# A change to a kernel

A Trainium2 kernel in raw Bass. Each change is traced through the code before it is run; then its result is given, and at the end why.

## The inputs

From the reference program:

~~~python
D_MODEL = 1024
BATCH = 1
SEQ = 2048
DEPTH = 1
HEAD_DIM = 64
MIX_WIDTH = D_MODEL
RWKV_WIDTH = MIX_WIDTH // 2
ATTN_WIDTH = MIX_WIDTH - RWKV_WIDTH
RWKV_HEADS = RWKV_WIDTH // HEAD_DIM
ATTN_Q_HEADS = ATTN_WIDTH // HEAD_DIM
ATTN_KV_HEADS = 2
ATTN_GROUP = ATTN_Q_HEADS // ATTN_KV_HEADS
DECAY_LORA = 64
ICLR_LORA = 64
GATE_LORA = 128
N_DIRS = 2
WINDOW = 128
BLOCK = 128
REL_BUCKETS = 32
REL_MAX_DIST = 128
D_FF = ((8 * D_MODEL // 3 + 127) // 128) * 128
CONV_WIDTH = 3
NORM_EPS = 1e-6
LNX_EPS = 64e-5
RWKV_SPLITS = [RWKV_WIDTH, 2 * RWKV_WIDTH, 3 * RWKV_WIDTH,
               3 * RWKV_WIDTH + DECAY_LORA, 3 * RWKV_WIDTH + DECAY_LORA + ICLR_LORA]
RWKV_COLS = 3 * RWKV_WIDTH + DECAY_LORA + ICLR_LORA + GATE_LORA
KV_COLS = ATTN_KV_HEADS * HEAD_DIM
ATTN_COLS = ATTN_WIDTH + 2 * KV_COLS
N_IN = RWKV_COLS + ATTN_COLS
kernel_name = "hybrid_rwkv7_swa_convglu_encoder"
_drawn_inputs = setup_inputs
def setup_inputs(seed: int = 0) -> dict:
    key = jax.random.key(seed)
    ks = jax.random.split(key, 26)
    L, C = DEPTH, RWKV_WIDTH
    nrm = lambda k, shape, s: jax.random.normal(k, shape, jnp.float32) * s
    return {
        "x": nrm(ks[0], (BATCH, SEQ, D_MODEL), 1.0),
        "g_mix": 1.0 + nrm(ks[1], (L, D_MODEL), 0.02),
        "w_in": nrm(ks[2], (L, D_MODEL, N_IN), D_MODEL ** -0.5),
        "mu_prev": jax.random.uniform(ks[3], (L, RWKV_COLS), jnp.float32, 0.0, 0.5),
        "mu_next": jax.random.uniform(ks[4], (L, RWKV_COLS), jnp.float32, 0.0, 0.5),
        "w0": jax.random.uniform(ks[5], (L, N_DIRS, C), jnp.float32, -6.5, -1.0),
        "w2": nrm(ks[6], (L, N_DIRS, DECAY_LORA, C), 0.1),
        "a0": nrm(ks[7], (L, N_DIRS, C), 0.3),
        "a2": nrm(ks[8], (L, N_DIRS, ICLR_LORA, C), 0.5 * ICLR_LORA ** -0.5),
        "g2": nrm(ks[9], (L, GATE_LORA, C), GATE_LORA ** -0.5),
        "k_k": 0.85 + nrm(ks[10], (L, C), 0.05),
        "k_a": 1.0 + nrm(ks[11], (L, C), 0.05),
        "r_k": nrm(ks[12], (L, RWKV_HEADS, HEAD_DIM), 0.1),
        "lnx_w": 1.0 + nrm(ks[13], (L, C), 0.02),
        "lnx_b": nrm(ks[14], (L, C), 0.01),
        "q_gain": 1.0 + nrm(ks[15], (L, HEAD_DIM), 0.02),
        "k_gain": 1.0 + nrm(ks[16], (L, HEAD_DIM), 0.02),
        "rel_bias": nrm(ks[17], (REL_BUCKETS, ATTN_Q_HEADS), 0.3),
        "sink": nrm(ks[18], (L, ATTN_Q_HEADS), 0.5),
        "w_out": nrm(ks[19], (L, MIX_WIDTH, D_MODEL), MIX_WIDTH ** -0.5),
        "g_ffn": 1.0 + nrm(ks[20], (L, D_MODEL), 0.02),
        "w_up": nrm(ks[21], (L, D_MODEL, 2 * D_FF), D_MODEL ** -0.5),
        "conv_w": nrm(ks[22], (L, CONV_WIDTH, 2 * D_FF), CONV_WIDTH ** -0.5),
        "conv_b": nrm(ks[23], (L, 2 * D_FF), 0.01),
        "w_down": nrm(ks[24], (L, D_FF, D_MODEL), D_FF ** -0.5),
    }
def setup_inputs(seed=0):
    import zlib
    import numpy as np
    out = dict(_drawn_inputs(seed))
    spreads = {}
    factors = {'g_mix': 3.504,
     'w2': 4.276,
     'lnx_w': 28.062,
     'lnx_b': 60.821,
     'q_gain': 8.0,
     'k_gain': 8.0,
     'rel_bias': 7.87,
     'sink': 8.0,
     'g_ffn': 12.647,
     'conv_b': 24.917}
    for name, (base, spread) in spreads.items():
        noise = np.random.default_rng([zlib.crc32(name.encode()), seed]).standard_normal(out[name].shape)
        drawn = base * np.exp(spread * noise) if base else spread * noise
        out[name] = __import__('jax').numpy.asarray(drawn.astype(out[name].dtype))
    for name, factor in factors.items():
        out[name] = (out[name] * factor).astype(out[name].dtype)
    return out
~~~

## The kernel

This version passes the check below. Parts that the changes do not touch are left out, as marked.

~~~python
from contextlib import ExitStack
import numpy as np
import concourse.bass as bass
from concourse import mybir
ALU = mybir.AluOpType
ACT = mybir.ActivationFunctionType
AX_X = mybir.AxisListType.X
F32 = mybir.dt.float32
F32R = mybir.dt.float32r
P = 128
T = 2048
DM = 1024
KD = DM // P
NT = 512
TN = T // NT
HD = 64
RW = 512
RU = RW // P
R_TILES = 14
AH = 8
L = 64
NCH = T // L
NB = T // P
FT = 22
EPS = 1e-6
LNX_EPS = 64e-5
KAPPA = float(np.exp(-0.5))
# ... lines 28 to 60 left out
def prime(eng, sems):
    for s in sems:
        eng.sem_inc(s, 1)
def product(pe, out, w_hi, w_lo, x_hi, x_lo, start, stop):
    pe.matmul(out, w_hi, x_hi, start=start, stop=False)
    pe.matmul(out, w_hi, x_lo, start=False, stop=False)
    return pe.matmul(out, w_lo, x_hi, start=False, stop=stop)
# ... lines 68 to 76 left out
        sb = lambda n, s, t=F32: ctx.enter_context(nc.sbuf_tensor("first_" + n, s, t))
        ps = lambda n, s: ctx.enter_context(nc.psum_tensor("first_" + n, s, F32))
        S = semaphores(nc, ctx, "first", [
            "const_in", "rb_in", "ones_set", "bias_row", "bias_copied", "bias_out", "gained"]
            + [f"x_in{k}" for k in range(KD)] + ["q_saved0", "q_saved1"]
            + ["x_squared", "x_summed", "x_rooted", "x_inverted", "scaled", "high", "low",
               "w_in0", "w_in1", "w_hi", "w_lo", "projected", "copied", "squared", "summed", "rooted", "inverted", "normed",
               "turned", "v_copied"])
        xt = sb("xt", [P, KD, NT])
        sq = sb("sq", [P, 2, NT])
        inv = sb("inv", [P, NT])
        w = sb("w", [P, 2, KD, P])
        w_hi = sb("w_hi", [P, 2, KD, P], F32R)
        w_lo = sb("w_lo", [P, 2, KD, P], F32R)
# ... lines 91 to 103 left out
        toks = lambda n: slice(n * NT, (n + 1) * NT)
        is_qk = lambda g: g >= 0 and g % MT < QK
        qk_count = lambda g: g // MT * QK + min(g % MT, QK)
        def done(eng, name, n):
            if n > 0:
                eng.wait_ge(S[name], n)
# ... lines 110 to 115 left out
                def load_x(n, ks):
                    for k in ks:
                        done(sp, "low", (n - 1) * KD + k + 1)
                        sp.dma_start(xt[:, k], K.d["xT"][:, k, toks(n)]).then_inc(S[f"x_in{k}"], 16)
# ... lines 120 to 204 left out
                def high(n, ks):
                    for k in ks:
                        done(act, "scaled", n * KD + k + 1)
                        nc.scalar.activation(K.h_hi[:, k, toks(n)], xt[:, k], ACT.Copy,
                                             scale=K.vec("g_mix", k)).then_inc(S["high"], 1)
                def split(g):
                    done(act, f"w_in{g % 2}", 16 * (g // 2 + 1))
                    done(act, "projected", g - 1)
                    nc.scalar.copy(w_hi[:, g % 2], w[:, g % 2]).then_inc(S["w_hi"], 1)
# ... lines 214 to 267 left out
                def split(g):
                    done(pool, "w_hi", g + 1)
                    tt(w_lo[:, g % 2], w[:, g % 2], w_hi[:, g % 2].bitcast(F32), ALU.subtract).then_inc(
                        S["w_lo"], 1)
# ... lines 272 to 284 left out
                def low(n, ks):
                    for k in ks:
                        done(dve, "high", n * KD + k + 1)
                        nc.vector.scalar_tensor_tensor(
                            out=K.h_lo[:, k, toks(n)], in0=xt[:, k], scalar=K.vec("g_mix", k),
                            in1=K.h_hi[:, k, toks(n)].bitcast(F32), op0=ALU.mult,
                            op1=ALU.subtract).then_inc(S["low"], 1)
# ... lines 292 to 330 left out
        sb = lambda n, s: ctx.enter_context(nc.sbuf_tensor("attention_" + n, s, F32))
        ps = lambda n, s: ctx.enter_context(nc.psum_tensor("attention_" + n, s, F32))
        S = semaphores(nc, ctx, "attention", [
            "bias_in", "q_in0", "q_in1", "q_zeroed", "sink_set", "end_sink", "scored", "biased", "exped", "inverted",
            "scaled_pool", "scaled_dve", "turned", "copied_even", "copied_odd", "weighed", "out_copied",
            "out_saved0", "out_saved1"])
# ... lines 337 to 341 left out
        least, den, inv = (sb(n, [P, 2, AH]) for n in ("least", "den", "inv"))
# ... lines 343 to 351 left out
        def done(eng, name, n):
            if n > 0:
                eng.wait_ge(S[name], n)
# ... lines 355 to 372 left out
                def load(b):
                    done(sp, "scored", (b - 1) * AH)
                    for j in range(2):
                        rows = slice(HD * j, HD * j + HD)
                        sp.dma_start(q[rows, b % 2, HH * j:HH * j + HH],
                                     K.q_dram[rows, :, b * P:(b + 1) * P]).then_inc(S[f"q_in{b % 2}"], 16)
# ... lines 379 to 451 left out
                def copy(i, b, h):
                    if i % 2 == 0:
                        copy_turned(act, nc.scalar.copy, i, b, "copied_even")
# ... lines 455 to 495 left out
                def copy(i, b, h):
                    if i % 2:
                        copy_turned(dve, nc.vector.tensor_copy, i, b, "copied_odd")
# ... lines 499 to 503 left out
def rwkv_project_block(nc, K):
    RKV = 3 * RU
    with ExitStack() as ctx:
        sb = lambda n, s, t=F32: ctx.enter_context(nc.sbuf_tensor("rwkv_project_" + n, s, t))
        S = semaphores(nc, ctx, "rwkv_project", ["padded", "keep_a", "keep_set", "w_in", "w_hi", "w_lo"]
                       + [f"{n}{b}" for b in range(2)
                          for n in ("projected", "copied", "mixed0", "mixed1", "mixed2", "stored")]
                       + ["lora_copied", "lora_in", "w0_in"])
        w = sb("w", [P, KD, P])
        w_hi = sb("w_hi", [P, 2, KD, P], F32R)
        w_lo = sb("w_lo", [P, 2, KD, P], F32R)
# ... lines 515 to 517 left out
        p_proj = ctx.enter_context(nc.psum_tensor("p_rwkv", [P, 2, TN, NT], F32))
# ... lines 519 to 524 left out
                def load(m):
                    sp.dma_start(w[:, :, :].rearrange("p k c -> p (k c)"),
                                 w_dram[:, bass.ds(m, 1), :]).then_inc(S["w_in"], 16)
# ... lines 528 to 563 left out
                def split(m, b):
                    act.wait_ge(S["w_in"], m * 16 + 16)
                    nc.scalar.copy(w_hi[:, b], w[:, :, :]).then_inc(S["w_hi"], 1)
# ... lines 567 to 599 left out
                def split(m, b):
                    dve.wait_ge(S["w_hi"], m + 1)
                    nc.vector.tensor_tensor(w_lo[:, b], w[:, :, :], w_hi[:, b].bitcast(F32),
                                            ALU.subtract).then_inc(S["w_lo"], 1)
# ... lines 604 to 631 left out
def gates_block(nc, K):
# ... lines 633 to 636 left out
    with ExitStack() as ctx:
        sb = lambda n, s: ctx.enter_context(nc.sbuf_tensor("gates_" + n, s, F32))
        ps = lambda n, s: ctx.enter_context(nc.psum_tensor("gates_" + n, s, F32))
        S = semaphores(nc, ctx, "gates", [
            "tok_lora", "iclr_lora", "ss", "csum", "sig", "iclr", "sq", "log", "inv", "row", "kk", "b1",
            "ones", "less", "csum_out", "keep", "kd", "kn", "w_in", "k_in0", "k_in1", "saved0", "saved1"])
# ... lines 643 to 648 left out
        inv = sb("inv", [P, RU, NT])
        iclr = sb("iclr", [P, 3, NT])
        keep = sb("keep", [P, 2, NT])
        sig = sb("sig", [P, 2, RW])
# ... lines 653 to 660 left out
        def done(eng, name, n):
            if n > 0:
                eng.wait_ge(S[name], n)
# ... lines 664 to 666 left out
        with nc.Block() as block:
# ... lines 668 to 671 left out
                def load(n):
                    sp.dma_start(keys[:, n % 2].rearrange("p c m t -> p c (m t)"),
                                 src[:, n * CN:(n + 1) * CN, RU * L:2 * RU * L]).then_inc(
                        S[f"k_in{n % 2}"], 16)
# ... lines 676 to 698 left out
            def _(pe):
# ... lines 700 to 705 left out
                def running(g, n, i, d, t):
                    done(pe, "sig", g + 1)
                    done(pe, "csum_out", g - 1)
                    for u in range(RU):
                        mm = pe.matmul(p_csum[:, g % 2, u], sig[:, g % 2, u * P:(u + 1) * P], tri[:, d],
# ... lines 711 to 826 left out
def recurrence_block(nc, K):
    LAG = 8
# ... lines 829 to 831 left out
    BL = 32
    PARTS = (0.31, 0.62, 0.93, 1.0)
    SLOTS = range(-LAG - 1, NCH)
# ... lines 835 to 837 left out
    with ExitStack() as ctx:
        def sb(n, *s):
            return [ctx.enter_context(nc.sbuf_tensor(f"rec_{n}{d}", [P, *s], F32)) for d in range(2)]
        def one(n, *s):
            return ctx.enter_context(nc.sbuf_tensor("rec_" + n, [P, *s], F32))
        S = {}
        for n in ("in_even", "in_odd", "v_even", "v_odd", "y_even", "y_odd", "raw_even", "raw_odd", "kept_even",
# ... lines 845 to 848 left out
            S[n] = [ctx.enter_context(nc.semaphore(f"rec_{n}{d}")) for d in range(2)]
# ... lines 850 to 856 stand in the diff
        bt = sb("b", RING, RU, L)
# ... lines 858 to 862 left out
        toks = sb("toks", RU, 2, L)
# ... lines 864 to 871 left out
        low = sb("low", RU, L)
# ... lines 873 to 894 left out
        def done(eng, name, d, n):
            if n > 0:
                eng.wait_ge(S[name][d], n)
# ... lines 898 to 902 left out
        def solve(eng, ops, g, i):
# ... lines 904 to 912 left out
            for b in range(BL - 1):
# ... lines 914 to 917 left out
                product = part[:, 0:n * (b + 1)].rearrange("p (a c) -> p a c", c=b + 1)
# ... lines 919 to 925 left out
        with nc.Block() as block:
            @block.sync
            def _(sp):
                gat_dram = K.gates.rearrange("c p m t -> p c (m t)")
                rkv_dram = K.rkv.rearrange("c p m t -> p c (m t)")
                def load(f):
                    for d in DIRS:
                        done(sp, "ar", d, f - 1)
                        done(sp, "b", d, f - 1)
                        done(sp, "k", d, f - 1)
                        at = at_chunk(f, d)
                        sp.dma_start(inp[d][:, f % 2, 0:4 * RU].rearrange("p m t -> p (m t)"),
                                     gat_dram[:, at, FIRST[d] * RU * L:(FIRST[d] + 4) * RU * L]).then_inc(
                            S[parity("in", f)][d], 16)
                        sp.dma_start(inp[d][:, f % 2, 4 * RU:].rearrange("p m t -> p (m t)"),
                                     rkv_dram[:, at, 0:RU * L]).then_inc(S[parity("in", f)][d], 16)
# ... lines 942 to 1105 left out
            def _(act):
# ... lines 1107 to 1161 left out
                for c in SLOTS:
                    now, ahead, front, after = live(c), live(c + 1), live(c + LAG), live(c + LAG + 1)
# ... lines 1164 to 1176 left out
            def _(pool):
                tt = nc.gpsimd.tensor_tensor
# ... lines 1179 to 1191 left out
            def _(dve):
                tt = nc.vector.tensor_tensor
# ... lines 1194 to 1266 left out
                def merge(m, d):
                    done(dve, "corner", d, m + 1)
                    right = slice(BL, L) if d == 0 else slice(0, BL)
                    tt(Z[d][:, :, right], bank[d][1][:, :, 0:BL], Z[d][:, :, right], ALU.add).then_inc(
                        S["merged"][d], 1)
                for c in SLOTS:
                    now, ahead, front = live(c), live(c + 1), live(c + LAG)
# ... lines 1274 to 1289 left out
                    if ahead:
                        for d in DIRS:
# ... lines 1292 to 1298 stand in the diff
    EARLY = 6
    LATE = 2
    SLOTS = TN * KD
    with ExitStack() as ctx:
        sb = lambda n, s, t=F32: ctx.enter_context(nc.sbuf_tensor("mix_" + n, s, t))
        ps = lambda n, s: ctx.enter_context(nc.psum_tensor("mix_" + n, s, F32))
        S = semaphores(nc, ctx, "mix", [
            "g2_in", "w_in0", "w_in1", "w_hi", "w_lo", "y_in", "k_in", "v_in", "a_in", "x_in0", "x_in1", "x_in2",
# ... lines 1307 to 1313 stand in the diff
        hi = sb("hi", [P, KD, NT], F32R)
        lo = sb("lo", [P, KD, NT], F32R)
        attn = sb("attn", [P, RU, NT])
        y = sb("y", [P, 2, CN, RU, L])
        key, rv = [mix_keys(K, d) for d in range(2)], K.rv
        g2 = sb("g2", [P, RW])
        sq = sb("sq", [P, 2, NT])
# ... lines 1321 to 1327 stand in the diff
        by_chunk = lambda ap: ap.rearrange("p (c t) -> p c t", t=L)
        flat = lambda ap: ap.rearrange("p c m t -> p c (m t)")
        ORDER = list(range(RU, KD)) + list(range(RU))
        slots = range(-EARLY - 1, SLOTS)
# ... lines 1332 to 1337 stand in the diff
        def stage(at, body):
# ... lines 1339 to 1342 left out
        with nc.Block() as block:
            @block.sync
            def _(sp):
                def load_w(m):
                    done(sp, "w_lo", m - 1)
                    sp.dma_start(w[:, m % 2], K.d["w_out"][m]).then_inc(S[f"w_in{m % 2}"], 16)
# ... lines 1349 to 1359 left out
                def load_keys(n, at, rkv, gat):
                    done(sp, "dot", n * RU)
                    for d in range(2):
                        cols = GATE[f"kd_{d}"]
                        sp.dma_start(flat(key[d]), gat[:, at, cols.start * L:cols.stop * L]).then_inc(
                            S["k_in"], 16)
                    sp.dma_start(flat(rv[:, 0]), rkv[:, at, 0:RU * L]).then_inc(S["k_in"], 16)
                    done(sp, "with_bonus", n * RU)
                    sp.dma_start(flat(rv[:, 1]), rkv[:, at, 2 * RU * L:3 * RU * L]).then_inc(S["v_in"], 16)
                def load_x(s):
                    b = s % 3
                    if s >= 3:
# ... lines 1372 to 1377 stand in the diff
                sp.dma_start(g2[:, :], K.d["g2"]).then_inc(S["g2_in"], 16)
                for s in range(3):
                    load_x(s)
                for m in range(2, KD):
                    load_w(m)
                for s in range(SLOTS):
# ... lines 1384 to 1386 left out
                    done(sp, "added", s + 1)
# ... lines 1388 to 1400 stand in the diff
                def mean(g, n, u):
# ... lines 1402 to 1419 left out
                def project(s):
# ... lines 1421 to 1424 left out
                    for i, k in enumerate(ORDER):
                        if m == 0:
                            done(pe, "lo", n * KD + i + 1)
                        mm = product(pe, p_out[:, s % 3], w_hi[:, m, k], w_lo[:, m, k], hi[:, k], lo[:, k],
# ... lines 1429 to 1431 left out
                        elif i == KD - 1:
                            mm.then_inc(S["summed"], 1)
                def norm(n):
                    done(pe, "gathered", (n + 1) * (KD - 1))
                    done(pe, "total_root", n)
                    pe.matmul(p_total[:, :], K.const("all_ones"), total[:, :], start=True, stop=True).then_inc(
                        S["total"], 1)
                for s in slots:
                    if s >= 0:
                        project(s)
                    stage(s, mean)
# ... lines 1443 to 1449 stand in the diff
                def split_w(m):
                    done(act, f"w_in{m % 2}", 16 * (m // 2 + 1))
                    nc.scalar.copy(w_hi[:, m], w[:, m % 2]).then_inc(S["w_hi"], 1)
                def high(n):
                    for i, k in enumerate(ORDER):
                        if n >= 1:
                            done(act, "used", (n - 1) * KD + i + 1)
                        if k >= RU:
                            done(act, "a_in", 16 * (n + 1))
                            op = nc.scalar.copy(hi[:, k], attn[:, k - RU])
                        else:
                            done(act, "gated", n * RU + k + 1)
                            op = nc.scalar.copy(by_chunk(hi[:, k]), y[:, 0, :, k])
                        op.then_inc(S["hi"], 1)
# ... lines 1464 to 1468 left out
                def root(g, n, u):
                    done(act, "square_mean", g + 1)
                    nc.scalar.activation(sq[:, g % 2], p_var[:, :], ACT.Ln, scale=1.0 / HD,
                                         bias=K.vec("ln_eps")).then_inc(S["log"], 1)
                    done(act, "log", g + 1)
                    nc.scalar.activation(sq[:, g % 2], sq[:, g % 2], ACT.Exp, scale=-0.5).then_inc(S["inv"], 1)
                def square_x(s):
                    done(act, "added", s + 1)
                    done(act, "gathered", gathers(s - 1) if (s - 2) % KD == 0 else gathers(s - 2))
# ... lines 1478 to 1485 stand in the diff
                    if s >= 0 and m == 0:
                        high(s // KD)
# ... lines 1488 to 1490 left out
# ... lines 1491 to 1498 stand in the diff
                tt = nc.gpsimd.tensor_tensor
                def sums(g, n, u):
                    done(pool, "y_in", 32 * (n + 1))
                    tt(y[:, 0, :, u], y[:, 0, :, u], y[:, 1, :, u], ALU.add).then_inc(S["both"], 1)
                    done(pool, "k_in", 48 * n)
                    tt(key[0][:, :, u], key[0][:, :, u], key[1][:, :, u], ALU.add).then_inc(S["key0"], 1)
                def gather(s):
# ... lines 1506 to 1512 left out
                    tt(total[:, :], x_sq[:, 0] if m == 1 else total[:, :], x_sq[:, s % 2], ALU.add).then_inc(
# ... lines 1514 to 1519 stand in the diff
            def _(dve):
                tt = nc.vector.tensor_tensor
                stt = nc.vector.scalar_tensor_tensor
                def split_w(m):
                    done(dve, "w_hi", m + 1)
                    tt(w_lo[:, m], w[:, m % 2], w_hi[:, m].bitcast(F32), ALU.subtract).then_inc(S["w_lo"], 1)
                def low(n):
                    for i, k in enumerate(ORDER):
                        done(dve, "hi", n * KD + i + 1)
                        if k >= RU:
                            op = tt(lo[:, k], attn[:, k - RU], hi[:, k].bitcast(F32), ALU.subtract)
                        else:
                            op = tt(by_chunk(lo[:, k]), y[:, 0, :, k], by_chunk(hi[:, k].bitcast(F32)),
                                    ALU.subtract)
                        op.then_inc(S["lo"], 1)
# ... lines 1535 to 1541 left out
                def gated(g, n, u):
# ... lines 1543 to 1550 left out
                    stt(out=y[:, 0, :, u], in0=y[:, 0, :, u], scalar=K.vec("lnx_b", u), in1=rv[:, 1, :, u],
                        op0=ALU.add, op1=ALU.add).then_inc(S["with_bonus"], 1)
                    done(dve, "with_bonus", g + 1)
                    done(dve, "gate", g + 1)
                    tt(y[:, 0, :, u], y[:, 0, :, u], by_chunk(p_gate[:, :]), ALU.mult).then_inc(S["gated"], 1)
                def add_x(s):
# ... lines 1557 to 1561 left out
                    done(dve, f"x_in{s % 3}", 16 * (s // 3 + 1))
# ... lines 1563 to 1570 stand in the diff
                        invert(s // KD - 1)
                    if -EARLY <= s < KD - EARLY:
                        split_w(s + EARLY)
                    stage(s - 2, gated)
# ... lines 1575 to 1580 stand in the diff
    with ExitStack() as ctx:
        sb = lambda n, s, t=F32: ctx.enter_context(nc.sbuf_tensor("up_" + n, s, t))
        by_dve = ["c0g", "c1g", "c2g", "c0v", "c1v", "c2v", "act0", "act1"]
# ... lines 1584 to 1602 stand in the diff
                body(j, False)
            body(FT - 1, True)
        with nc.Block() as block:
# ... lines 1606 to 1618 stand in the diff
                def store(j):
                    sp.wait_ge(S["act1"], j + 2)
# ... lines 1621 to 1632 stand in the diff
                        load(half + 2)
                    store(0)
                def body(j, last):
                    if not last:
                        for half in range(2):
                            sp.wait_ge(S["w_lo"], j * 2 + half + 2)
                            load(j * 2 + half + 2)
                    store(j)
                pairs(sp, first, body)
                sp.wait_ge(S["saved"], 16 * FT + 16)
# ... lines 1643 to 1659 stand in the diff
                        pe.wait_ge(S["w_lo"], j * 2 + half + 1)
                        for n in range(TN):
                            pe.wait_ge(S["copied_" + c], j * TN + n + 1)
                            quarter(half, n)
# ... lines 1664 to 1674 stand in the diff
            def _(act):
# ... lines 1676 to 1688 stand in the diff
                    act.wait_ge(S["proj_" + c], j * TN + n + 2)
                    nc.scalar.copy(raw[:, half, 1 + n * NT:1 + (n + 1) * NT],
                                   p_u[:, half, n]).then_inc(S["copied_" + c], 1)
                def gate(j):
                    act.wait_ge(S["c2g"], j + 2)
# ... lines 1694 to 1705 stand in the diff
                    split(2, 0)
# ... lines 1707 to 1719 left out
                pairs(act, first, body)
# ... lines 1721 to 1736 stand in the diff
                    dve.wait_ge(S["copied_" + c], j * TN + 2 * TN)
                    dve.wait_ge(S["act1"], j + 1)
                    if c == "v":
                        dve.wait_ge(S["saved"], j * 16 + 16)
# ... lines 1741 to 1746 left out
                    stt(out=con[:, half], in0=raw[:, half, 2:T + 2], scalar=cw(2, half, j),
                        in1=con[:, half], op0=ALU.mult, op1=ALU.add).then_inc(S["c2" + c], 1)
                def product_out(j):
                    dve.wait_ge(S["sig"], j + 2)
                    nc.vector.tensor_tensor(con[:, 0], con[:, 0], sig[:, :], ALU.mult).then_inc(S["act0"], 1)
                    dve.wait_ge(S["act0"], j + 2)
# ... lines 1753 to 1764 stand in the diff
                    taps(1, 0)
# ... lines 1766 to 1774 left out
def down_block(nc, K):
    SLOTS = FT // 2
    with ExitStack() as ctx:
        sb = lambda n, s, t=F32: ctx.enter_context(nc.sbuf_tensor("down_" + n, s, t))
        S = semaphores(nc, ctx, "down", [f"w_in{k}" for k in range(FT)] + [f"act_in{k}" for k in range(SLOTS)]
                       + ["x_in", "w_hi", "w_lo", "act_hi", "act_lo", "summed", "added", "saved"])
        w = sb("w", [P, FT, DM])
        w_hi = sb("w_hi", [P, 2, DM], F32R)
        w_lo = sb("w_lo", [P, 2, DM], F32R)
# ... lines 1784 to 1786 left out
        xt = sb("x2", [P, KD, NT])
# ... lines 1788 to 1790 left out
        x2_dram = K.x2_dram.rearrange("m p t -> p m t")
# ... lines 1792 to 1796 left out
        with nc.Block() as block:
            @block.sync
            def _(sp):
                sp.sem_inc(S["saved"], 16)
# ... lines 1801 to 1844 left out
            def _(act):
                act.sem_inc(S["summed"], 2 * KD)
                def split(n, k):
                    act.wait_ge(S["summed"], (n * FT + k + 1) * KD)
                    act.wait_ge(S[f"w_in{k}"], 16)
                    nc.scalar.copy(w_hi[:, k % 2], w[:, k]).then_inc(S["w_hi"], 1)
                    act.wait_ge(S[f"act_in{k % SLOTS}"], n * 32 + 16 * (k // SLOTS) + 16)
                    nc.scalar.copy(at_hi[:, k % 2], at[:, k % SLOTS]).then_inc(S["act_hi"], 1)
# ... lines 1853 to 1860 left out
            def _(dve):
                dve.sem_inc(S["added"], KD)
                def split(n, k):
                    dve.wait_ge(S["w_hi"], n * FT + k + 1)
                    nc.vector.tensor_tensor(w_lo[:, k % 2], w[:, k], w_hi[:, k % 2].bitcast(F32),
                                            ALU.subtract).then_inc(S["w_lo"], 1)
                    dve.wait_ge(S["act_hi"], n * FT + k + 1)
                    nc.vector.tensor_tensor(at_lo[:, k % 2], at[:, k % SLOTS], at_hi[:, k % 2].bitcast(F32),
                                            ALU.subtract).then_inc(S["act_lo"], 1)
# ... lines 1870 to 1886 left out
def build(nc, d, out):
    K = Kit()
    K.nc = nc
    K.d = d
    K.out = out
    cat, ncst = columns_at(CONST_COLS)
    vat, nvec = columns_at(VECS)
    K.vec_at = vat
    K.bias_rows = nc.dram_tensor("bias_rows", [AH, BIAS_COPIES, 512], F32, kind=d["_scratch"]).ap()
    K.rkv = nc.dram_tensor("rkv_chunks", [NCH, P, 3 * RU, L], F32, kind=d["_scratch"]).ap()
    K.gates = nc.dram_tensor("gate_chunks", [NCH, P, len(GATES) * RU, L], F32, kind=d["_scratch"]).ap()
    K.q_dram = nc.dram_tensor("q_dram", [P, AH // 2, T], F32, kind=d["_scratch"]).ap()
    K.v_chunks = nc.dram_tensor("v_chunks", [NCH, P, RU * L], F32, kind=d["_scratch"]).ap()
# ... lines 1900 to 1906 stand in the diff
        K.consts = sb("consts_sb", [P, ncst])
        K.vecs = sb("vecs_sb", [P, nvec])
        K.const = lambda n: K.consts[:, cat[n][0]:cat[n][1]]
        K.vec = lambda n, i=None: (K.vecs[:, vat[n][0]:vat[n][1]] if i is None
                                   else K.vecs[:, vat[n][0] + i:vat[n][0] + i + 1])
        phases(nc, K)
# ... lines 1913 to 1919 stand in the diff
            attention_block(nc, K)
        K.xg = right.enter_context(hold("xg", [P, T], F32, "right"))
        K.xw = small.enter_context(hold("xw", [P, T], F32, "right"))
        K.lora = small.enter_context(hold("lora", [P, 4, RW], F32, "right"))
# ... lines 1924 to 1936 stand in the diff
    import concourse.bacc as _bacc
# ... lines 1938 to 1950 left out
    w_in = g["w_in"][0]
    full = lambda v: _np.full((128, 1), v, _np.float32)
    twice = lambda a: _np.concatenate([a, a]).reshape(128, 1)
    vec = dict(eps=full(EPS), tiny=full(1e-12), ln_eps=full(LNX_EPS),
# ... lines 1955 to 1967 left out
    w_up = g["w_up"][0]
    laid = dict(
# ... lines 1970 to 1975 left out
        w_up=_np.stack([tiles(w_up[:, :FT * 128], slice(None)), tiles(w_up[:, FT * 128:], slice(None))],
# ... lines 1977 to 1988 left out
~~~

## The check

Each version is built for the chip and then run in the instruction-level simulator with its race detector on. The run must end, and the outputs must be finite and agree with the reference within bounds. A version can fail by a data race, a semaphore race, a deadlock, NaN or inf, wrong values, a read of memory that it has not written, or a refusal by the build. The simulator fills memory that was never written with NaN and refuses most reads of bytes that still belong to an earlier tile. The race detector takes semaphore waits and drains, with what follows from them, as order. Queue order serves between TensorE's matmuls and transposes, except in the row-tile case below; on another engine it does not order a compute instruction's write after an earlier compute instruction's read, whatever the distance. It also counts as data races, when nothing orders them, two engines on one PSUM bank and 32-partition quadrant, reads included; two matmuls from different row tiles of one tiling mode into one bank and quadrant; and two Pool instructions in which different Q7 cores both read or both write the same 16 partitions, the cores being counted from each operand's start partition. A wait on an engine's compute instruction covers its earlier compute instructions. Most reads of SBUF or PSUM bytes last written under another tensor's name are refused, padding included.

## Change 1, to the kernel above

~~~diff
--- before.py
+++ after.py
@@ -850,7 +850,7 @@
         G = {n: ctx.enter_context(nc.semaphore("rec_" + n)) for n in
              ("init", "mask_in", "turned", "solved", "returned", "step", "eye_zero", "eye_set", "first_quarter_in")}
         INIT = 8 + 2 * 4
-        inp = K.inp
+        inp = [K.inp[:, d] for d in range(2)]
         dec = sb("dec", RU, L + 2)
         grow = sb("grow", 2, RU, L)
         ar = sb("ar", RING, RU, 2 * L)
@@ -1292,7 +1292,7 @@
                             merge(c + 1, d)
         end_phase(nc, {(n, d): s[d] for n, s in S.items() for d in range(2)} | G)
 def mix_keys(K, d):
-    flat = K.inp[d].rearrange("p b m t -> p (b m t)")
+    flat = K.inp[:, d].rearrange("p b m t -> p (b m t)")
     return flat[:, 0:NT * RU].rearrange("p (c m t) -> p c m t", m=RU, t=L)
 def mix_block(nc, K):
     CN = NT // L
@@ -1307,7 +1307,8 @@
             "saved0", "saved1", "saved2", "both", "key0", "mean", "centred", "squared", "key1",
             "square_mean", "dot", "gate", "log", "inv", "norm0", "bonus", "with_bonus", "gated", "hi", "lo",
             "used", "summed", "added", "x_squared", "gathered", "total", "total_root", "total_inv",
-            "inv_saved"])
+            "x0_in", "x1_in", "x0_scaled", "x1_scaled", "h0_hi", "h0_lo", "h1_hi", "h1_lo", "up_w_in", "up_w_hi",
+            "up_w_lo", "ahead"])
         w = sb("w", [P, 2, KD, P])
         w_hi = sb("w_hi", [P, KD, KD, P], F32R)
         w_lo = sb("w_lo", [P, KD, KD, P], F32R)
@@ -1321,7 +1322,6 @@
         xt = sb("x", [P, 3, NT])
         x_sq = sb("x_sq", [P, 2, NT])
         total = sb("total", [P, NT])
-        inv = sb("inv", [P, NT])
         p_out = ps("p_out", [P, 3, NT])
         p_mean, p_var, p_dot, p_gate, p_total = (ps(n, [P, NT]) for n in (
             "p_mean", "p_var", "p_dot", "p_gate", "p_total"))
@@ -1332,6 +1332,14 @@
         first = lambda n: -EARLY if n == 0 else (n - 1) * KD + LATE
         item_at = {first(n) + u: (n * RU + u, n, u) for n in range(TN) for u in range(RU)}
         toks = lambda n: slice(n * NT, (n + 1) * NT)
+        x_next = y.rearrange("p j c m t -> p (j c m t)").rearrange("p (k t) -> p k t", t=NT)
+        AHEAD = (TN - 1) * KD + 1
+        def ahead(s, lag):
+            k = (s - AHEAD - lag) * 4
+            return range(k, k + 4) if 0 <= k < KD else ()
+        def weight_ahead(s, lag):
+            half = s - AHEAD - 3 - lag
+            return (half,) if half in (0, 1) else ()
         def done(eng, name, n):
             if n > 0:
                 eng.wait_ge(S[name], n)
@@ -1372,6 +1380,9 @@
                         sp.wait_ge(S[f"saved{b}"], 16 * (s // 3))
                         sp.wait_ge(S["x_squared"], s - 2)
                     sp.dma_start(xt[:, b], K.d["xT"][:, s % KD, toks(s // KD)]).then_inc(S[f"x_in{b}"], 16)
+                def load_next(n):
+                    sp.dma_start(x_next, K.x2_dram.rearrange("m p t -> p m t")[:, :, toks(n)]).then_inc(
+                        S[f"x{n}_in"], 16)
                 load_w(0)
                 load_quarter(0)
                 load_w(1)
@@ -1388,13 +1399,18 @@
                     sp.dma_start(K.x2_dram[m][:, toks(n)], xt[:, s % 3]).then_inc(S[f"saved{s % 3}"], 16)
                     if s + 3 < SLOTS:
                         load_x(s + 3)
-                    if m == 3 and n >= 1 or s == SLOTS - 1:
-                        for q in ([n - 1] if m == 3 else [n]):
-                            done(sp, "total_inv", q + 1)
-                            sp.dma_start(K.inv2_dram[:, toks(q)], inv[:, :]).then_inc(S["inv_saved"], 16)
+                    if s == AHEAD:
+                        done(sp, "lo", TN * KD)
+                        done(sp, "dot", TN * RU)
+                        load_next(0)
+                        sp.dma_start(K.up_w.rearrange("p i k c -> p i (k c)"),
+                                     K.d["w_up"].rearrange("i p k c -> p i (k c)")[:, 0:2]).then_inc(
+                            S["up_w_in"], 16)
+                    if s == AHEAD + 4:
+                        done(sp, "h0_lo", KD)
+                        load_next(1)
                 for b in range(3):
                     sp.wait_ge(S[f"saved{b}"], 16 * len(range(b, SLOTS, 3)))
-                sp.wait_ge(S["inv_saved"], 16 * TN)
             @block.tensor
             def _(pe):
                 ones = K.const("heads_ones")
@@ -1443,7 +1459,19 @@
                     stage(s - 1, sums)
                     if s > KD and s % KD == 1:
                         norm(s // KD - 1)
+                def up_ahead(half):
+                    done(pe, "up_w_lo", half + 1)
+                    for k in range(KD):
+                        mm = product(pe, K.up_p[:, half, 0], K.up_hi[:, half, k], K.up_lo[half][:, k],
+                                     K.h0_hi[:, k], K.h0_lo[:, k], k == 0, k == KD - 1)
+                    mm.then_inc(S["ahead"], 1)
+                done(pe, "h0_lo", KD)
+                done(pe, "added", SLOTS - 1)
+                up_ahead(0)
                 norm(TN - 1)
+                done(pe, "log", TN * RU)
+                up_ahead(1)
+                pe.wait_ge(S["ahead"], 2)
             @block.scalar
             def _(act):
                 act.preload_act_table_set("natural_log_exp_and_others")
@@ -1478,8 +1506,7 @@
                     nc.scalar.activation(x_sq[:, s % 2], xt[:, s % 3], ACT.Square).then_inc(S["x_squared"], 1)
                 def total_root(n):
                     done(act, "total", n + 1)
-                    done(act, "inv_saved", 16 * n)
-                    nc.scalar.activation(inv[:, :], p_total[:, :], ACT.Sqrt, scale=1.0 / DM,
+                    nc.scalar.activation(K.inv_all[:, toks(n)], p_total[:, :], ACT.Sqrt, scale=1.0 / DM,
                                          bias=K.vec("eps")).then_inc(S["total_root"], 1)
                 for s in slots:
                     m = s % KD
@@ -1491,8 +1518,21 @@
                     if s >= 0:
                         square_x(s)
                     stage(s, square)
+                    for k in ahead(s, 2):
+                        done(act, "with_bonus", TN * RU)
+                        done(act, "x0_scaled", k + 1)
+                        nc.scalar.activation(K.h0_hi[:, k], x_next[:, k], ACT.Copy,
+                                             scale=K.vec("g_ffn", k)).then_inc(S["h0_hi"], 1)
+                    for half in weight_ahead(s, 0):
+                        done(act, "up_w_in", 16)
+                        nc.scalar.copy(K.up_hi[:, half], K.up_w[:, half]).then_inc(S["up_w_hi"], 1)
                     if s > KD and m == 1:
                         total_root(s // KD - 1)
+                for k in range(KD):
+                    done(act, "added", SLOTS)
+                    done(act, "x1_scaled", k + 1)
+                    nc.scalar.activation(K.h_hi[:, k, 0:NT], x_next[:, k], ACT.Copy,
+                                         scale=K.vec("g_ffn", k)).then_inc(S["h1_hi"], 1)
                 total_root(TN - 1)
             @block.gpsimd
             def _(pool):
@@ -1514,6 +1554,16 @@
                         S["gathered"], 1)
                 for s in slots:
                     stage(s + 1, sums)
+                    for k in ahead(s, 1):
+                        done(pool, "x0_in", 16)
+                        done(pool, "total_inv", 1)
+                        tt(x_next[:, k], x_next[:, k], K.inv_all[:, toks(0)], ALU.mult).then_inc(S["x0_scaled"], 1)
+                    if s == SLOTS - 1:
+                        for k in range(KD):
+                            done(pool, "x1_in", 16)
+                            done(pool, "total_inv", 2)
+                            tt(x_next[:, k], x_next[:, k], K.inv_all[:, toks(1)], ALU.mult).then_inc(
+                                S["x1_scaled"], 1)
                     if s >= 0:
                         gather(s)
             @block.vector
@@ -1563,8 +1613,12 @@
                     tt(xt[:, s % 3], p_out[:, s % 3], xt[:, s % 3], ALU.add).then_inc(S["added"], 1)
                 def invert(n):
                     done(dve, "total_root", n + 1)
-                    nc.vector.reciprocal(inv[:, :], inv[:, :]).then_inc(S["total_inv"], 1)
+                    nc.vector.reciprocal(K.inv_all[:, toks(n)], K.inv_all[:, toks(n)]).then_inc(S["total_inv"], 1)
                 for s in slots:
+                    for half in weight_ahead(s, 1):
+                        done(dve, "up_w_hi", half + 1)
+                        tt(K.up_lo[half][:, :, :], K.up_w[:, half], K.up_hi[:, half].bitcast(F32),
+                           ALU.subtract).then_inc(S["up_w_lo"], 1)
                     if s >= 0 and s % KD == 0:
                         low(s // KD)
                     if s > KD and s % KD == 2:
@@ -1575,6 +1629,14 @@
                     if s >= 0:
                         add_x(s)
                     stage(s, centre)
+                    for k in ahead(s, 3):
+                        done(dve, "h0_hi", k + 1)
+                        stt(out=K.h0_lo[:, k], in0=x_next[:, k], scalar=K.vec("g_ffn", k),
+                            in1=K.h0_hi[:, k].bitcast(F32), op0=ALU.mult, op1=ALU.subtract).then_inc(S["h0_lo"], 1)
+                for k in range(KD):
+                    done(dve, "h1_hi", k + 1)
+                    stt(out=K.h_lo[:, k, 0:NT], in0=x_next[:, k], scalar=K.vec("g_ffn", k),
+                        in1=K.h_hi[:, k, 0:NT].bitcast(F32), op0=ALU.mult, op1=ALU.subtract).then_inc(S["h1_lo"], 1)
                 invert(TN - 1)
         end_phase(nc, S)
 def up_block(nc, K):
@@ -1584,19 +1646,19 @@
         by_act = ["copied_g", "copied_v", "sig"]
         by_pe = ["proj_g", "proj_v"]
         S = semaphores(nc, ctx, "up", by_dve + by_act + by_pe + [
-            "w_in", "w_hi", "w_lo", "padded", "saved", "x_in0", "x_in1", "inv_in", "x_scaled", "h_hi", "h_lo"])
-        w = sb("w", [P, KD, P])
-        w_hi = sb("w_hi", [P, 2, KD, P], F32R)
-        w_lo = sb("w_lo", [P, 2, KD, P], F32R)
+            "w_in", "w_hi", "w_lo", "padded", "saved", "x_in0", "x_in1", "x_scaled", "h_hi", "h_lo"])
+        w, w_hi, w_lo, con, sig = K.up_w[:, 0], K.up_hi, K.up_lo, K.up_con, K.inv_all
         raw = sb("raw", [P, 2, T + 2])
-        con = sb("con", [P, 2, T])
-        sig = sb("sig", [P, T])
-        p_u = ctx.enter_context(nc.psum_tensor("up_p", [P, 2, TN, NT], F32))
+        p_u = K.up_p
         w_dram = K.d["w_up"].rearrange("i p k c -> p i (k c)")
         cw = lambda tap, half, j: K.vecs[:, bass.ds(j + (K.vec_at["conv_w"][0] + (2 * tap + half) * FT), 1)]
         cb = lambda half, j: K.vecs[:, bass.ds(j + (K.vec_at["conv_b"][0] + half * FT), 1)]
         x2 = lambda k: con[:, k // 4, (k % 4) * NT:(k % 4 + 1) * NT]
         toks = lambda n: slice(n * NT, (n + 1) * NT)
+        def h_at(n, k):
+            if n == 0:
+                return K.h0_hi[:, k], K.h0_lo[:, k]
+            return K.h_hi[:, k, toks(n - 1)], K.h_lo[:, k, toks(n - 1)]
         def pairs(eng, first, body):
             first()
             with eng.Fori(1, FT - 1) as j:
@@ -1606,13 +1668,13 @@
             @block.sync
             def _(sp):
                 sp.sem_inc(S["saved"], 16)
+                sp.sem_inc(S["w_in"], 32)
                 def load(item):
                     sp.dma_start(w[:, :, :].rearrange("p k c -> p (k c)"),
                                  w_dram[:, bass.ds(item, 1), :]).then_inc(S["w_in"], 16)
                 def load_x(n):
                     for i in range(2):
-                        if n >= 1:
-                            sp.wait_ge(S["h_lo"], (n - 1) * KD + 4 * i + 4)
+                        sp.wait_ge(S["h_lo"], (n - 2) * KD + 4 * i + 4)
                         sp.dma_start(con[:, i].rearrange("p (k t) -> p k t", t=NT),
                                      K.x2_dram.rearrange("m p t -> p m t")[:, 4 * i:4 * i + 4, toks(n)]).then_inc(
                             S[f"x_in{i}"], 16)
@@ -1621,12 +1683,7 @@
                     sp.dma_start(K.act_out.rearrange("j p t -> p j t")[:, bass.ds(j, 1), :],
                                  con[:, 1]).then_inc(S["saved"], 16)
                 def first():
-                    load(0)
-                    sp.dma_start(sig[:, :], K.inv2_dram[:, :]).then_inc(S["inv_in"], 16)
-                    load_x(0)
-                    sp.wait_ge(S["w_lo"], 1)
-                    load(1)
-                    for n in range(1, TN):
+                    for n in range(2, TN):
                         load_x(n)
                     for half in range(2):
                         sp.wait_ge(S["w_lo"], half + 2)
@@ -1643,17 +1700,19 @@
             @block.tensor
             def _(pe):
                 prime(pe, [S[n] for n in by_pe])
+                prime(pe, [S[n] for n in by_pe])
                 def quarter(half, n):
                     for k in range(KD):
-                        mm = product(pe, p_u[:, half, n], w_hi[:, half, k], w_lo[:, half, k],
-                                     K.h_hi[:, k, toks(n)], K.h_lo[:, k, toks(n)], k == 0, k == KD - 1)
+                        x_hi, x_lo = h_at(n, k)
+                        mm = product(pe, p_u[:, half, n], w_hi[:, half, k], w_lo[half][:, k],
+                                     x_hi, x_lo, k == 0, k == KD - 1)
                     mm.then_inc(S["proj_" + "gv"[half]], 1)
                 def first():
-                    for n in range(TN):
+                    for n in range(1, TN):
                         for half in range(2):
                             pe.wait_ge(S["w_lo"], half + 1)
                             if half == 0:
-                                pe.wait_ge(S["h_lo"], (n + 1) * KD)
+                                pe.wait_ge(S["h_lo"], n * KD)
                             quarter(half, n)
                 def body(j, last):
                     for half, c in enumerate("gv"):
@@ -1664,11 +1723,11 @@
                 pairs(pe, first, body)
             @block.gpsimd
             def _(pool):
-                pool.wait_ge(S["inv_in"], 16)
-                for n in range(TN):
+                pool.sem_inc(S["x_scaled"], KD)
+                for n in range(2, TN):
                     for k in range(KD):
                         if k % 4 == 0:
-                            pool.wait_ge(S[f"x_in{k // 4}"], 16 * (n + 1))
+                            pool.wait_ge(S[f"x_in{k // 4}"], 16 * (n - 1))
                         nc.gpsimd.tensor_tensor(x2(k), x2(k), sig[:, toks(n)], ALU.mult).then_inc(
                             S["x_scaled"], 1)
             @block.scalar
@@ -1676,13 +1735,15 @@
                 for c in "gv":
                     act.sem_inc(S["copied_" + c], TN)
                 prime(act, [S["sig"]])
+                act.sem_inc(S["w_hi"], 2)
+                act.sem_inc(S["h_hi"], KD)
                 def split(item, half):
                     act.wait_ge(S["w_in"], item * 16 + 16)
                     nc.scalar.copy(w_hi[:, half], w[:, :, :]).then_inc(S["w_hi"], 1)
                 def high(n):
                     for k in range(KD):
-                        act.wait_ge(S["x_scaled"], n * KD + k + 1)
-                        nc.scalar.activation(K.h_hi[:, k, toks(n)], x2(k), ACT.Copy,
+                        act.wait_ge(S["x_scaled"], (n - 1) * KD + k + 1)
+                        nc.scalar.activation(K.h_hi[:, k, toks(n - 1)], x2(k), ACT.Copy,
                                              scale=K.vec("g_ffn", k)).then_inc(S["h_hi"], 1)
                 def take(half, j, n):
                     c = "gv"[half]
@@ -1694,12 +1755,9 @@
                     act.wait_ge(S["act0"], j + 1)
                     nc.scalar.activation(sig[:, :], con[:, 0], ACT.Sigmoid).then_inc(S["sig"], 1)
                 def first():
-                    split(0, 0)
                     act.wait_ge(S["padded"], 2)
-                    high(0)
-                    split(1, 1)
                     for n in range(TN):
-                        if n + 1 < TN:
+                        if 1 <= n < TN - 1:
                             high(n + 1)
                         for half in range(2):
                             take(half, 0, n)
@@ -1721,16 +1779,18 @@
             @block.vector
             def _(dve):
                 prime(dve, [S[n] for n in by_dve])
+                dve.sem_inc(S["w_lo"], 2)
+                dve.sem_inc(S["h_lo"], KD)
                 def split(item, half):
                     dve.wait_ge(S["w_hi"], item + 1)
-                    nc.vector.tensor_tensor(w_lo[:, half], w[:, :, :], w_hi[:, half].bitcast(F32),
+                    nc.vector.tensor_tensor(w_lo[half][:, :, :], w[:, :, :], w_hi[:, half].bitcast(F32),
                                             ALU.subtract).then_inc(S["w_lo"], 1)
                 stt = nc.vector.scalar_tensor_tensor
                 def low(n):
                     for k in range(KD):
-                        dve.wait_ge(S["h_hi"], n * KD + k + 1)
-                        stt(out=K.h_lo[:, k, toks(n)], in0=x2(k), scalar=K.vec("g_ffn", k),
-                            in1=K.h_hi[:, k, toks(n)].bitcast(F32), op0=ALU.mult,
+                        dve.wait_ge(S["h_hi"], (n - 1) * KD + k + 1)
+                        stt(out=K.h_lo[:, k, toks(n - 1)], in0=x2(k), scalar=K.vec("g_ffn", k),
+                            in1=K.h_hi[:, k, toks(n - 1)].bitcast(F32), op0=ALU.mult,
                             op1=ALU.subtract).then_inc(S["h_lo"], 1)
                 def taps(half, j):
                     c = "gv"[half]
@@ -1753,12 +1813,9 @@
                     dve.wait_ge(S["c2v"], j + 2)
                     nc.vector.tensor_tensor(con[:, 1], con[:, 0], con[:, 1], ALU.mult).then_inc(S["act1"], 1)
                 def first():
-                    split(0, 0)
                     for half in range(2):
                         nc.vector.memset(raw[:, half, 0:T + 2:T + 1], 0.0).then_inc(S["padded"], 1)
-                    low(0)
-                    split(1, 1)
-                    for n in range(1, TN):
+                    for n in range(2, TN):
                         low(n)
                     taps(0, 0)
                     split(2, 0)
@@ -1900,7 +1957,6 @@
     K.attn_out = nc.dram_tensor("attn_out", [P, RU, T], F32, kind=d["_scratch"]).ap()
     K.y_dirs = nc.dram_tensor("y_dirs", [2, NCH, P, RU * L], F32, kind=d["_scratch"]).ap()
     K.x2_dram = nc.dram_tensor("x2_dram", [KD, P, T], F32, kind=d["_scratch"]).ap()
-    K.inv2_dram = nc.dram_tensor("inv2_dram", [P, T], F32, kind=d["_scratch"]).ap()
     K.act_out = nc.dram_tensor("act_out", [FT, P, T], F32, kind=d["_scratch"]).ap()
     with ExitStack() as ctx:
         sb = lambda n, s: ctx.enter_context(nc.sbuf_tensor(n, s, F32))
@@ -1913,7 +1969,8 @@
 def phases(nc, K):
     hold = lambda n, s, t=F32, side="left": nc.sbuf_tensor(n, s, t, side=side)
     wide = [P, KD, T]
-    right, small = ExitStack(), ExitStack()
+    right, small, shared = ExitStack(), ExitStack(), ExitStack()
+    right.enter_context(hold("edge", [P, L // 8], F32, "right"))
     with hold("h_hi", wide, F32R) as K.h_hi, hold("h_lo", wide, F32R) as K.h_lo:
         with hold("k_t", [P, T]) as K.k_t, hold("v_tok", [P, NB, P]) as K.v_tok:
             first_block(nc, K)
@@ -1924,13 +1981,24 @@
         rwkv_project_block(nc, K)
     gates_block(nc, K)
     small.close()
-    K.rv = right.enter_context(hold("rv", [P, 2, T // TN // L, RU, L], F32, "right"))
-    K.inp = [right.enter_context(hold(f"rec_inp{d}", [P, 2, 5 * RU, L], F32, "right")) for d in range(2)]
+    K.rv = shared.enter_context(hold("rv", [P, 2, T // TN // L, RU, L], F32, "right"))
+    K.inp = shared.enter_context(hold("rec_inp", [P, 2, 2, 5 * RU, L], F32, "right"))
+    shared.close()
+    K.h0_hi = right.enter_context(hold("h0_hi", [P, KD, NT], F32R, "right"))
+    K.h0_lo = right.enter_context(hold("h0_lo", [P, KD, NT], F32R, "right"))
+    K.up_lo = [right.enter_context(hold("up_w_lo0", [P, KD, P], F32R, "right"))]
     recurrence_block(nc, K)
+    K.up_lo.append(right.enter_context(hold("up_w_lo1", [P, KD, P], F32R, "right")))
+    K.inv_all = right.enter_context(hold("inv_all", [P, T], F32, "right"))
+    later = [P, KD, T - NT]
+    with (hold("up_w_hi", [P, 2, KD, P], F32R) as K.up_hi, hold("h2_hi", later, F32R) as K.h_hi,
+          hold("h2_lo", later, F32R) as K.h_lo, hold("up_w", [P, 2, KD, P]) as K.up_w,
+          hold("up_con", [P, 2, T]) as K.up_con, nc.psum_tensor("up_p", [P, 2, TN, NT], F32) as K.up_p):
+        pass
     mix_block(nc, K)
+    with hold("up_held", [P, 2 * KD * P + 2 * KD * (T - NT) + 2 * KD * P + 2 * T]):
+        up_block(nc, K)
     right.close()
-    with hold("h2_hi", wide, F32R) as K.h_hi, hold("h2_lo", wide, F32R) as K.h_lo:
-        up_block(nc, K)
     down_block(nc, K)
 def kernel(**inputs):
     import numpy as _np
~~~

### Trace

1. Hunks in order.
- Recurrence and `mix_keys`: `K.inp` becomes one tensor `[P,2,2,20,64]`, sliced by direction.
- Mix setup: semaphores added, `inv` and `inv_saved` dropped, `x_next` is a view of `y`, `AHEAD` = 25.
- Mix SP: `load_next`, the `up_w` load, no inv2 stores.
- Mix PE: `up_ahead` into `K.up_p`. Act, Pool and DVE: scaling and splitting for token quarters 0 and 1 and for weight halves 0 and 1.
- Up: shared tensors replace local ones, counts are primed, quarter 0 of PE is skipped, loads start at n=2.
- `build` and `phases`: `inv2_dram` dropped, `shared` stack, early-released holds, `up_held`.

2. Right-side bytes. `rv` is 2*8*4*64*4 = 16 KiB and `rec_inp` is 2*2*20*64*4 = 20 KiB, both released at once. `h0_hi` 16, `h0_lo` 16 and `up_w_lo0` 4 take the same 36 KiB. By stack order `h0_hi` lies on `rv`, and the other two lie on `rec_inp`. `up_w_lo1` and `inv_all` lie beyond and alias nothing live.

3. Left-side bytes, in KiB from the common base. Up: `up_w_hi` 0-8, `h2_hi` 8-56, `h2_lo` 56-104, `up_w` 104-112, `up_con` 112-128. Mix: `w` 0-8, `w_hi` 8-40, `w_lo` 40-72, `hi` 72-88, `lo` 88-104, `attn` 104-112, `y` 112-128, then g2, sq, x, x_sq and total to 146. `up_held` is 2048+24576+2048+4096 = 32768 floats = 128 KiB, so `raw` starts at 128 and misses the data carried over.

4. Space in mix: 146 left, plus right edge 32 B, xg 8, 36, 4 and 8 = 56, so 202 KiB + 32 B. The usable size is about 208 KiB. `ncst` and `nvec` are not printed, so the total cannot be closed; about 6 KiB remains for them. Recurrence grows by only the 32 B of `edge`.

5. Can the `up_w` load at s=25 hit live `attn`? SP waits `lo` 32. The last `low(3)` is issued by DVE at s=24 and each step waits `hi`, so both readers of `attn` are done. `load_next(0)` overwrites `y` after the same wait plus `dot` 16; `both`, mean and gating precede `gated`, then `hi` and `lo`. Both targets are free.

6. Does `load_next(0)` read finished DRAM? Stores s=0..7 are needed. At s=25 SP has just run `load_x(28)`, waiting `saved1` ≥ 144, with exactly nine stores issued on it. `saved0` and `saved2` were waited similarly at s=24 and s=23. The quarter is complete. At s=29 the stores 8..15 are equally old, and `done(sp, "h0_lo", KD)` covers the earlier Pool, Act and DVE uses of `x_next`.

7. `h0_hi` over `rv`: Act waits `with_bonus` 16, the last DVE read of `rv[:,1]`. `rv[:,0]` is covered by `dot`, through `x0_in` and `x0_scaled`. `h0_lo` over the keys: DVE waits `h0_hi`, which inherits SP's `dot` wait. `up_w_lo0` over the keys: `up_w_hi` waits `up_w_in`, again after `dot`. `up_w_hi` over `w`: the `lo` wait covers DVE's earlier `split_w` reads, since those precede it on the engine.

8. Slot schedule and deadlock. Pool: k 0-3 at s=26, 4-7 at s=27. Act: s=27 and 28. DVE: s=28 and 29. Weight halves: Act 28, 29; DVE 29, 30. DVE at s=29 waits `up_w_hi` 1, which Act issues at s=28 after `added` 29, given by DVE at s=28. DVE at s=30 waits `up_w_hi` 2, from Act at s=29, needing `added` 30 from s=29. Pool at s=27 needs gather(26), hence `x_squared` 27 from Act s=26. Every dependence points backwards. Pool's x0 work needs `total_inv` 1, made at DVE s=10.

9. Tail. Pool at s=31 waits `x1_in`, issued by SP at s=29 after `h0_lo` 8, which DVE finishes in s=29; then gather(31) runs. Act's h1 writes wait `added` 32, and `add_x(31)` follows the last project, so PE is done with `w_hi`, `w_lo`, `hi` and `lo`. PE's norm(3) waits `gathered` 28, reached by gather(31). No cycle appears.

10. PSUM. `up_p` is eight banks, half*4+n. Mix has `p_out` 0-2, mean 3, var 4, dot 5, gate 6, total 7. `up_ahead(0)` writes bank 0: the last user is s=30 (30%3=0), and `done(pe, "added", SLOTS - 1)` waits 31. DVE may still read bank 1 for s=31, a different bank. `up_ahead(1)` writes bank 4 after `log` 16, the last Ln on `p_var`. `norm` touches bank 7. The Trainium skill warns of collisions per bank and quadrant; none coincide. Each group begins with start=True and is read later under `up_p`.

11. Up counts. `w_in` is primed 32; load(2) makes 48, matching `item * 16 + 16`. `w_lo` is primed 2: load(2) passes, load(3) waits 3 from split(2,0). `load_x(2)` waits `h_lo` 4 and 8 against the primed 8; n=3 waits 12 and 16, produced by low(2). Pool waits `x_in` 16 then 32. `x_scaled`: high(2) waits 9..16, with 8 primed. `h_hi` likewise.

12. PE: `proj` is primed 2. Take n=0 waits 2 and reads the carried bank; n=1 waits 3, from quarter 1; n=3 waits 5. The total 2+3 equals the old 1+4. `h_lo` waits are 8, 16, 24, and the total is 8+16 = 24. Indices `toks(n-1)` are 0:512 (written in mix), 512:1024 and 1024:1536, inside 1536.

13. WAR on `con` when taps begin: DVE's wait on `copied` follows `proj` 5, which follows PE's wait for `h_lo` 24, so all x2 reads are closed. `sig` is overwritten by Sigmoid only after Act itself waited every `x_scaled`.

14. Removed block: SP formerly waited `total_inv` and `inv_saved`. Now the last `invert(TN - 1)` and `h1_lo` have no waiter in mix, and Pool reads `inv_all[:, toks(3)]` in up. Ordering rests on the `nc.Block` exit and `end_phase`, whose body is not printed. PE's explicit `ahead` wait raises the question, yet each phase already hands SBUF and PSUM to the next through that boundary. Nothing printed shows it failing.

15. Operand legality: Pool touches only SBUF; F32R tiles are written by copy or subtract as before; slicing `K.inp[:, d]` keeps contiguous rows. The `w_up` items 0:2 match the item numbering of `w_dram`.

16. Weighing: no certain fault was found. Remaining risks are the phase boundary after the final reciprocal, unseen constant sizes against the 6 KiB left, and use of released handles. The riskiest new access is `up_ahead(0)` into the bank of `p_out`, closed by `done(pe, "added", SLOTS - 1)`. The forecast is a pass.

Verdict before the run: it passes the check (chance of passing: 71 in 100).

### Result

The version passed the check. It also gave the right result on a Trainium2 chip.

## Why change 1 passed

A near version read memory that it had not written, or went out of bounds:

~~~text
RuntimeError: Attempt to read data for psum tensor up_p (id: 29) accessed memory that's potentially conflicting with
  - up_p_ahead (line 1996, 
~~~

From that version to this one:

~~~diff
--- before.py
+++ after.py
@@ -1650,5 +1650,5 @@
         w, w_hi, w_lo, con, sig = K.up_w[:, 0], K.up_hi, K.up_lo, K.up_con, K.inv_all
         raw = sb("raw", [P, 2, T + 2])
-        p_u = ctx.enter_context(nc.psum_tensor("up_p", [P, 2, TN, NT], F32))
+        p_u = K.up_p
         w_dram = K.d["w_up"].rearrange("i p k c -> p i (k c)")
         cw = lambda tap, half, j: K.vecs[:, bass.ds(j + (K.vec_at["conv_w"][0] + (2 * tap + half) * FT), 1)]
@@ -1994,5 +1994,5 @@
     with (hold("up_w_hi", [P, 2, KD, P], F32R) as K.up_hi, hold("h2_hi", later, F32R) as K.h_hi,
           hold("h2_lo", later, F32R) as K.h_lo, hold("up_w", [P, 2, KD, P]) as K.up_w,
-          hold("up_con", [P, 2, T]) as K.up_con, nc.psum_tensor("up_p_ahead", [P, 2, TN, NT], F32) as K.up_p):
+          hold("up_con", [P, 2, T]) as K.up_con, nc.psum_tensor("up_p", [P, 2, TN, NT], F32) as K.up_p):
         pass
     mix_block(nc, K)
~~~

The riskiest point is `up_ahead`. It writes finished sums into `K.up_p[:, half, 0]` during `mix_block`, and `up_block` skips that quarter on TensorE (`for n in range(1, TN)`). The first `take(half, 0, 0)` then copies them out of `p_u[:, half, n]`.

The rule comes from the check's text and the message: most reads of bytes last written under another tensor's name are refused. The near version allocated `up_p_ahead` for the write and a second tensor, `up_p`, in `up_block`. The message refuses a read of `up_p` as conflicting with `up_p_ahead`; the failing read is likely the first `take`, since the printed message does not name it. Here `p_u = K.up_p` makes writer and reader one tensor.

The banks are also free in time. `up_p` needs 2*4 banks, so the two early groups use banks 0 and 4, if the mix tensors are placed in order from bank 0. Bank 0 last held `p_out` for slot 30, covered by `done(pe, "added", SLOTS - 1)`, that is 31. Bank 4 held `p_var`, covered by `done(pe, "log", TN * RU)`, that is 16. The PSUM page says two engines on one bank and quadrant collide; these waits prevent it. Priming `proj` to 2 lets take 0 pass, and quarters 1 to 3 bring it to 5.

The trace in hindsight. Step 10 decided it: it placed the early groups in banks 0 and 4, tied them to the `added` 31 and `log` 16 waits, and noted that they are read later under `up_p`. It did not quote `p_u = K.up_p`, and step 16 left released handles as an open risk; the pass settles that for this checker. Step 4 rested on unprinted `ncst` and `nvec`; the build settles the space. Step 14 rested on the unprinted body of `end_phase`; the simulator pass settles that order for the checker, and the separate chip run gave the right result.

To carry over. When work is moved ahead into an earlier phase and its result stays in PSUM, check that the later reader uses the same tensor as the writer, not a second allocation over the same banks, and that waits cover each bank's last user.
